# A change to a kernel

A Trainium2 kernel in raw Bass. Each change is traced through the code before it is run; then its result is given, and at the end why.

## The inputs

From the reference program:

~~~python
D_MODEL = 1024
BATCH = 1
SEQ = 512
DEPTH = 2
GRID_W = 64
CTX_LEN = 256
HEAD_DIM = 64
N_HEADS_A = 8
N_KV_A = 2
N_HEADS_B = 8
N_KV_B = 2
BRANCH_WIDTH = 512
CONV_K = 3
WINDOW = 128
Q_BLOCK = 128
N_BRANCH = 3
N_EXPERTS = 16
EXPERT_HIDDEN = 1024
CAPACITY_FACTOR = 2
ROPE_BASE = 10000.0
EPS = 1e-6
NEG_INF = -1e30
KV_A = N_KV_A * HEAD_DIM
KV_B = N_KV_B * HEAD_DIM
KV_END = 2 * KV_A + 2 * KV_B
OFF_QA = KV_END
OFF_QB = OFF_QA + N_HEADS_A * HEAD_DIM
OFF_CONV = OFF_QB + N_HEADS_B * HEAD_DIM
OFF_GATE = OFF_CONV + 3 * BRANCH_WIDTH
PROJ_WIDTH = OFF_GATE + N_BRANCH * D_MODEL
DEPTH_2 = 1
A_HEADS = D_MODEL // (2 * HEAD_DIM)
A_KV_HEADS = max(1, A_HEADS // 4)
A_WINDOW = 128
B_HEADS = D_MODEL // (2 * HEAD_DIM)
B_PATTERNS = ((128, 1), (512, 4), (2048, 16))
BLOCK = 128
ROPE_THETA = 10000.0
NEG = -1e30
A_WIDTH = A_HEADS * HEAD_DIM
A_KV_WIDTH = A_KV_HEADS * HEAD_DIM
B_WIDTH = B_HEADS * HEAD_DIM
MIX_WIDTH = A_WIDTH + B_WIDTH
IN_WIDTH = sum(IN_SPLITS)
def setup_inputs(seed=0):
    out = dict(first_inputs(seed))
    for name, value in second_inputs(seed + 1).items():
        if name != "x":
            out[name + "_2"] = value
    return out
def setup_inputs(seed=0):
    import zlib
    import numpy as np
    out = dict(_drawn_inputs(seed))
    spreads = {}
    factors = {'ctx': 3.119,
     'g_mix': 4.549,
     'g_ffn': 5.887,
     'qg_a': 8.0,
     'kg_a': 8.0,
     'qg_b': 8.0,
     'kg_b': 8.0,
     'sink_b': 8.0,
     'norm_gain_2': 2.706,
     'q_norm_a_2': 8.0,
     'k_norm_a_2': 8.0,
     'sinks_a_2': 8.0,
     'q_norm_b_2': 8.0,
     'k_norm_b_2': 8.0}
    for name, (base, spread) in spreads.items():
        noise = np.random.default_rng([zlib.crc32(name.encode()), seed]).standard_normal(out[name].shape)
        drawn = base * np.exp(spread * noise) if base else spread * noise
        out[name] = __import__('jax').numpy.asarray(drawn.astype(out[name].dtype))
    for name, factor in factors.items():
        out[name] = (out[name] * factor).astype(out[name].dtype)
    return out
~~~

## The kernel

This version passes the check below. Parts that the changes do not touch are left out, as marked.

~~~python
from contextlib import ExitStack
import numpy as np
import concourse.bass as bass
from concourse import mybir
F32 = mybir.dt.float32
ALU = mybir.AluOpType
ACT = mybir.ActivationFunctionType
AX = mybir.AxisListType
P = 128
D = 1024
KD = D // P
NX, NC = 512, 256
NT = NX + NC
DEPTH = 2
HD = 64
# ... lines 16 to 20 left out
CX, CC = 2 * NX // E, 2 * NC // E
SCALE = HD ** -0.5
NEG = -1e30
CH = 256
RING = 6
MORE = 13
KV_END, OFF_QA, OFF_QB, OFF_CONV, OFF_GATE = 512, 512, 1024, 1536, 3072
# ... lines 28 to 34 stand in the diff
PROWS = (80, 92)
M_DIL, M_BAND, M_PREV, M_NEXT = 0, 4 * P, 2 * P, 4 * P
def constants():
    c = np.zeros((P, C_END), np.float32)
    c[:, C_ID:C_ID + P] = np.eye(P)
    for w in range(2):
# ... lines 41 to 51 stand in the diff
        dist = P * b + q - k
        count = ((dist >= 0) & (dist <= 128)) * 1 + ((dist >= 0) & (dist % 4 == 0)) + ((dist >= 0) & (dist % 16 == 0))
        c[:, C_MASK2 + M_DIL + n * P:C_MASK2 + M_DIL + (n + 1) * P] = np.where(
            count > 0, np.log(np.maximum(count, 1)) / SCALE, NEG)
    c[:, C_MASK2 + M_BAND:C_MASK2 + M_BAND + P] = np.where(k > q, 0, NEG)
    c[:, C_MASK2 + M_BAND + P:C_MASK2 + M_BAND + 2 * P] = np.where(k <= q, 0, NEG)
    c[:, C_MASK + M_PREV:C_MASK + M_PREV + P] = np.where(k >= q, 0, NEG)
    c[:, C_MASK + M_NEXT:C_MASK + M_NEXT + P] = np.where(k <= q, 0, NEG)
    c[:, C_IOTA:C_IOTA + NX] = np.arange(NX)
    n4 = HD // 4
    inv = np.float32(10000.0) ** (-np.arange(n4, dtype=np.float32) / np.float32(n4))
    t = np.arange(NX)
    ang = np.concatenate([(t // 64).astype(np.float32)[:, None] * inv, (t % 64).astype(np.float32)[:, None] * inv], 1)
    n2 = HD // 2
    inv2 = np.float32(10000.0) ** (-np.arange(n2, dtype=np.float32) / np.float32(n2))
# ... lines 67 to 75 stand in the diff
        self.sem, self.at = sem, {k: n + 1 for n, k in enumerate(keys)}
        assert len(self.at) == len(keys)
def program(nc, x, c, ctx_in, c_ctx, w_ada, b_ada, g_mix, g_ffn, w_in, qg_a, kg_a, qg_b, kg_b, sink_b, conv_w,
            w_branch, w_out, w_router, w_e_gate, w_e_up, w_e_down, norm_gain_2, w_in_2, q_norm_a_2, k_norm_a_2,
            sinks_a_2, q_norm_b_2, k_norm_b_2, w_out_2, consts, out):
    with ExitStack() as stack:
        def sb(name, shape):
            return stack.enter_context(nc.sbuf_tensor(name, shape, F32))
        def sem(name):
            return stack.enter_context(nc.semaphore(name))
        ps = stack.enter_context(nc.psum_tensor("ps", [P, 8 * 512], F32))
# ... lines 87 to 94 left out
        con = sb("con", [P, C_HELD])
# ... lines 96 to 107 left out
        pr = sb("prob", [P, 4, NT])
# ... lines 109 to 125 left out
        half_rows = nc.dram_tensor("expert_sums_c", (2 * NC, D // 2), F32).ap()
        sums = {"x": nc.dram_tensor("expert_sums_x", (NX, D), F32).ap(), "c": half_rows.rearrange("(t h) f -> t (h f)", h=2)}
        clear = qbuf[:, 0:D]
        sq, rs = sqrs[:, 0:NT], sqrs[:, NT:2 * NT]
        ident = con[:, C_ID:C_ID + P]
        prob, probT = pr[:, 0:2, :], pr[:, 2:4, :]
# ... lines 132 to 138 stand in the diff
            "p (b k a) (g t) -> p b k a g t", b=2, k=2, g=2)
        mrow = [sq[:, n * CH:(n + 1) * CH] for n in (1, 2)]
        mrow2 = sq[:, CH:3 * CH].rearrange("p (w f) -> p w f", w=2)
        macc = [[vbuf[:, 0:D], vbuf[:, D:2 * D]],
                [kbuf[:, 0:D], pr[:].rearrange("p k t -> p (k t)")[:, 0:D]]]
        ADA_GROUPS = [(m, g) for m in range(DEPTH) for g in range(6) if (m, g) >= (0, 2)]
# ... lines 145 to 170 left out
        def four(cols):
            return cols.rearrange("p (k t) -> p k t", k=4)
# ... lines 173 to 175 left out
        weight_sums = [four(b) for b in (kbuf[:, D:D + 512], vbuf[:, 2 * D:2 * D + 512], pr[:].rearrange("p k t -> p (k t)")[:, D:D + 512],
                                         rs[:, 0:512])]
        iota = con[:, C_IOTA:C_IOTA + NX]
        flat = pr[:].rearrange("p k t -> p (k t)")
# ... lines 180 to 209 left out
        wrs = pr[:, 3, 0:2 * KD * E].rearrange("p (w k e) -> p w k e", w=2, k=KD)
        bcol = pr[0:E, 3, 256:258]
        diag = pr[0:E, 3, 288:288 + 2 * E].rearrange("p (w e) -> p w e", w=2)
        brep = pr[:, 3, 320:320 + 6 * E].rearrange("p (t e) -> p t e", t=6)
        rtok = lsum[:, 0, :]
        s_cond = sem("cond_loaded")
        s_ident, s_const, s_param, s_x, s_rope2, s_router, s_out = (sem(n) for n in (
# ... lines 217 to 228 left out
        def units_first(l, br):
            units = []
            streams = [("x", i) for i in range(NX // P)] + ([("c", i) for i in range(NC // P)] if l == 0 else [])
            for st, i in streams:
# ... lines 233 to 243 left out
                for g in range(4):
                    units.append(dict(br=br, q0=q0, t=q0 // P, g=g, heads=(g, 4 + g), kj=br,
                                      segs=segs, lo=lo, hi=hi, tiles=tiles, mask=mask, vcols=(0, HD)))
            return units
        def units_second(br):
            units = []
            for i in range(NX // P):
                a = max(0, i - 1) if br == 0 else 0
                n = (i - a + 1) * P
                for g in range(4):
                    heads = (g, 4 + g) if br == 0 else (2 * g, 2 * g + 1)
                    units.append(dict(br=br, q0=i * P, t=i, g=g, heads=heads, kj=0 if br == 0 else g, segs=[(0, n, a * P)],
                                      lo=0, hi=n, tiles=list(range(a, i + 1)),
                                      mask=M_BAND + 2 * P - n if br == 0 else M_DIL + 4 * P - n,
                                      vcols=(0, HD) if br == 0 else (P + heads[0] * HD, P + heads[1] * HD)))
# ... lines 259 to 278 left out
        def attention_order(l):
            units = UNITS[l]
            n, behind = len(units), TURN_BEHIND[l]
            order, side = [], side_steps(l)
            for s in range(n + 2 + behind):
                p = s - behind
                banks = (len(units[p]["tiles"]) + 1) // 2 if 0 <= p < n else 0
                if s < n:
                    order.append(("S", l, s))
                if p % 4 == 3 and 3 <= p < n:
                    order.append(("Q", l, p // 4))
                if banks:
                    order.append(("T", l, p, 0))
                if side:
                    order += side.pop(0)
                if s < n:
                    order.append(("E", l, s))
                    if s % 4 == 3 and (l, units[s]["br"]) in SINK:
                        order.append(("K", l, s // 4))
                if banks > 1:
                    order.append(("T", l, p, 1))
                if p % 4 == 0 and p >= 4:
                    order.append(("R", l, p // 4 - 1))
                if p >= 2:
                    h, part = (p - 2) // 2, p % 2
                    if h < n // 2:
                        order.append(("V", l, h, part))
                        if part and h % 2:
                            order.append(("O", l, h // 2))
                if banks > 2:
                    order.append(("T", l, p, 2))
# ... lines 310 to 329 stand in the diff
            if l > 0:
                return jobs
            def long(j):
                return {"hsum": 0, "wsum": 0, "gate2": 2}.get(j[0], 1)
            assert not any(j[0] in SHORT for j in jobs)
            groups = [(m, g) for m in range(DEPTH) for g in range(6) if (m, g) >= (0, 2)]
            todo = [("acc",) + group + (q,) for group in groups for q in range(4)]
            count, passed, share = len(todo), 0, sum(map(long, jobs)) - 4
            order, due = [], []
            for j in jobs:
                order.append(j)
                passed += long(j)
                while due and due[0][0] <= passed:
                    order.append(due.pop(0)[1])
                while todo and (count - len(todo)) * share < passed * count:
                    k = todo.pop(0)
                    order.append(k)
# ... lines 347 to 349 left out
            return order + [k for _, k in due]
# ... lines 351 to 377 left out
        def plan_layer(l):
# ... lines 379 to 387 left out
            for at, p in enumerate(pairs):
# ... lines 389 to 407 left out
        def of(*kinds):
            return [j for j in every if j[0] in kinds]
        def event(name, keys):
            return Count(sem(name), keys)
        sq_ready = event("square_ready", [("n", 0, "mix", d) for d in range(KD)] + of("lg") + [("n", 2, "mix", d) for d in range(KD)])
# ... lines 413 to 415 left out
        xw_ready = event("mixed_in", of("wout"))
        rw_ready, diag_ready = event("router_scaled", of("rb")), event("router_bias_diag", of("rb"))
# ... lines 418 to 426 left out
        xT_ready, first_added = event("x_turned", list(range(1, KD, 2))), sem("first_squares_added")
        hs_of = {n: [j for j in PLAN[n] if j[0] == "hs"] for n in range(3)}
        rms_ready = event("root_ready", [("norm", 0, "mix")] + hs_of[0] + [("ss", 0, "x"), ("ss", 0, "c"), ("norm", 1, "mix", 0), ("norm", 1, "mix", NX)]
                          + hs_of[1] + [("ss", 1, "x"), ("norm", 2, "mix")] + hs_of[2])
        hs_number = {j: n for m in range(3) for n, j in enumerate(hs_of[m])}
# ... lines 432 to 437 stand in the diff
        oc_ready = event("conv_ready", of("conv_b"))
        s_ready = event("scores_copied", [j + (a,) for j in of("S") for a in range(2)])
        p_ready = event("exp_ready", [j + (a,) for j in of("E") for a in range(2)])
        sd_ready = event("sink_shifted", of("K"))
        sx_ready = event("sink_exp_ready", of("K"))
        rc_ready = event("row_sum_inverted", of("Q"))
        bank_jobs = [of("T", "R")[r::2] for r in range(2)]
# ... lines 445 to 447 left out
        pv_done = event("values_summed", of("V"))
        oT_ready = event("outT_ready", of("O"))
# ... lines 450 to 458 left out
        token_sums_ready, weight_sums_ready = event("token_sums_ready", of("hsum")), event("weight_sums_ready", of("wsum"))
        seven_full = event("seven_products_full", [j[1:] + (p,) for j in of("gate2") for p in SEVEN])
        first_product = event("first_product_copied", [j[1:] for j in of("gate2")])
        seven_added = event("seven_products_added", [j[1:] + (q,) for j in of("gate2") for q in ("u2", "u3", "22", "21", "12")])
        pair_sigmoid = event("gate_pair_sigmoid", [j[1:] + (q,) for j in of("gate2") for q in ("c", "11", "22", "21", "12")[j[1]:]])
        sig_ready = event("gate_sigmoid", of("gate", "silg"))
        gate_used = event("gate_used", of("branch", "silg"))
        ada_copied = event("modulation_copied", [j for j in of("adf") if j[3] == 3] + of("rsum"))
        ada_done = event("modulation_ready", of("adft", "adag"))
        acc_used = event("modulation_chunk_used", of("acc"))
# ... lines 469 to 473 left out
        tok_ready = event("tok_ready", of("tok"))
# ... lines 475 to 482 left out
        xt_ready, out_added = event("x_in_token_order", of("xt")), event("out_added", of("wt"))
# ... lines 484 to 489 left out
        def first_pieces(i):
# ... lines 491 to 501 left out
            else:
                for n, u in enumerate((12, 13, 14, 17)):
                    put(u, ("back", i, 2 * n), ("back", i, 2 * n + 1))
                for n, u in enumerate((18, 19)):
# ... lines 506 to 523 left out
        for i in range(ROUNDS):
            for u in range(AHEAD if i == 0 else 0, 4 * len(HALF_ORDER)):
# ... lines 526 to 532 left out
                for n, part in enumerate((1, "c") if by_pair else (0, 1, "c")):
# ... lines 534 to 554 left out
        def side_pieces(i):
# ... lines 556 to 562 left out
            else:
                for d, r in enumerate((20, 22, 24, 26, 28, 30, 34, 38)):
# ... lines 565 to 608 left out
        def second_place(r):
# ... lines 610 to 615 left out
            in_turn.append(in_turn.pop(0))
            return in_turn[-1]
        first_turn = [None] * RING + list(FIRST_PLACES)
        def first_place(i):
# ... lines 620 to 622 left out
            first_turn.append(first_turn.pop(0))
# ... lines 624 to 636 left out
        def cols(w, lo, n):
# ... lines 638 to 640 left out
        def plain(w, lo):
            return [((slice(None), 8, slice(None), slice(0, CH)), cols(w, lo, CH))]
        def paired(w, lo, jj):
            hs = [2 * jj, 4 + 2 * jj, 2 * jj + 1, 5 + 2 * jj]
            return [((slice(None), 8, slice(None), slice(n * HD, (n + 1) * HD)), cols(w, lo + h * HD, HD))
                    for n, h in enumerate(hs)]
        def by_heads(w, lo, n, k):
            return [((slice(a * HD, (a + 1) * HD), k, slice(0, 4), slice(0, n)),
                     w[a * 4 * HD:(a + 1) * 4 * HD, lo:lo + n].rearrange("(g d) f -> d g f", d=HD)) for a in range(2)]
# ... lines 650 to 709 left out
        def chunk_dmas(key):
            name, l = key[0], key[1]
            if len(key) == 2:
# ... lines 713 to 715 left out
                if name == "wout2":
                    return by_heads(w_out_2[0], l * CH, CH, 8) + [
                        ((slice(None), 8, slice(4, 8), slice(0, CH)), cols(w_out_2[0, 4 * P:], l * CH, CH))]
                return plain(w_in_2[0], off[name] + l * CH)
            n, wi = key[-1], w_in[l]
            if name in ("adf", "acc"):
                return [((slice(None), 2, slice(None), slice(None)),
# ... lines 723 to 729 left out
            if name == "branch":
                if key[2] < 2:
                    return by_heads(w_branch[l, key[2]], n * CH, CH, 8)
                return [((slice(None), 8, slice(0, 4), slice(0, CH)), cols(w_branch[l, key[2]], n * CH, CH))]
# ... lines 734 to 782 left out
        def qk_dest(l, name):
            if l < 2:
                return {"ka": k3[:, 0, :], "kb": k3[:, 1, :]}.get(name) if name[0] == "k" else o4[:, "ab".index(name[1]), int(name[2]), :]
            return {"ka": k2a, "qa": q2a, "kb": k2b, "qb": q2b}[name[:2]][:, int(name[2:] or 0), :]
# ... lines 787 to 808 left out
        def turned_to(j):
            l, p, b = j[1:]
            n = min(2, len(UNITS[l][p]["tiles"]) - 2 * b)
            to = exps_of(l, p)[:, p // 2 % 2, 2 * b:2 * b + n, :, p % 2, :]
# ... lines 813 to 823 left out
        def _(pe):
# ... lines 825 to 839 left out
            def begin(key, slot=None):
                if slot is None:
                    slot, turn[0] = turn[0], (turn[0] + 1) % 3
                if slot == 2 and in_banks[0]:
                    for r in range(2):
                        pe.wait_ge(tb_done[r].sem, bank_at[r])
                    in_banks[0] = False
                n = used[slot]
                used[slot] += 1
                job[key] = [slot, n, None]
                if n:
                    pe.wait_ge(free[slot], n)
                return BANK[slot]
            def part(mm, key):
                slot = job[key][0]
                parts[slot] += 1
                mm.then_inc(full[slot], 1)
                job[key][2] = parts[slot]
# ... lines 858 to 871 left out
            def need(ev, key):
                pe.wait_ge(ev.sem, ev.at[key])
            seen_h = set()
            def product(key, ph, lhs, rhs, w, nk):
                b = begin(key)
# ... lines 877 to 887 left out
            def seven_products(j):
# ... lines 889 to 893 left out
                a = begin(j)
                b = a + 512
                c = begin(j + ("c",), HEAD_SUMS if l == 0 or j[3] % 2 else SIDE)
# ... lines 897 to 904 left out
                def context(m):
                    if m == 0:
                        begin(j + ("x",), SIDE)
# ... lines 908 to 929 left out
            def run(j):
                kind, l = j[0], j[1]
                if kind == "side":
# ... lines 933 to 935 left out
                    if q == 0:
                        if key[0] == "conv_c" and m == 0 and a == 0 or key == ("silg", 2, 4):
                            pe.wait_ge(free[HEAD_SUMS], used[HEAD_SUMS])
                        begin(key, SIDE)
# ... lines 940 to 946 left out
                elif kind == "nc":
                    pe.wait_ge(part_added.sem, part_added.at[NX])
                    b = begin(("norm", 1, "mix", NX))
                    part(pe.matmul(ps[:, b:b + NC], ones[:, :], h3[:, 0, NX:NT], start=True, stop=True), ("norm", 1, "mix", NX))
                elif kind == "xt":
                    t, h = j[2:]
                    b = begin(j, SIDE)
# ... lines 954 to 956 left out
                elif kind == "wt":
# ... lines 958 to 961 left out
                    b = begin(j)
# ... lines 963 to 967 left out
                elif kind in ("conv_c", "conv_x", "hsum", "wsum") or kind == "silg" and j in job:
                    pass
                elif kind == "gate2":
                    seven_products(j)
                elif kind in ("qk", "conv_b", "gate", "silg", "branch", "wout"):
# ... lines 973 to 983 left out
                    elif kind == "wout":
# ... lines 985 to 987 left out
                        b = begin(j)
# ... lines 989 to 994 left out
                elif kind == "v":
# ... lines 996 to 998 left out
                    b = begin(j)
# ... lines 1000 to 1005 left out
                elif kind == "adf":
                    g, q = j[2:]
                    if q == 0:
                        pe.wait_ge(sil_ready, 1)
                        begin(j[:3], HEAD_SUMS)
# ... lines 1011 to 1019 left out
                elif kind == "adft":
                    need(ada_copied, ("adf",) + j[1:] + (3,))
                    b = begin(j)
                    for h in range(2):
                        mm = pe.matmul(ps[:, b + 8 * h:b + 8 * (h + 1)], mrow[j[2]][:, h * P:(h + 1) * P], con[:, C_PICK:C_PICK + 8],
                                       start=True, stop=True)
                    part(mm, j)
                elif kind == "ns":
                    pe.wait_ge(first_added, 1)
                    b = begin(("norm", 0, "mix"))
# ... lines 1030 to 1032 left out
                elif kind == "pv":
                    pe.wait_ge(s_param[l], PARAM_DMAS[l] * 16)
                    b = begin(j)
# ... lines 1036 to 1039 left out
                elif kind == "rsum":
                    need(acc_used, ("acc",) + j[1:] + (3,))
                    b = begin(j)
# ... lines 1043 to 1047 left out
                elif kind == "adag":
                    need(ada_copied, ("rsum",) + j[1:])
                    b = begin(j)
                    for w in range(2):
                        for h in range(2):
                            o = b + 8 * w + 4 * h
                            mm = pe.matmul(ps[:, o:o + 4], mrow2[:, w, h * P:(h + 1) * P], con[:, C_PICK:C_PICK + 8:2],
                                           start=True, stop=True)
                    part(mm, j)
                elif kind == "rb":
                    pe.wait_ge(s_router, 16 * (l + 1))
                    need(ada_done, ("adag", l, SH2 // 8))
                    b = begin(j)
# ... lines 1061 to 1063 left out
                elif kind == "rr":
                    need(diag_ready, ("rb", l))
                    b = begin(j)
# ... lines 1067 to 1069 left out
                elif kind == "lg":
                    d, st = j[2:]
                    slot = HEAD_SUMS if st == "x" else SIDE
                    if d == 0:
                        begin(("lg", l, st), slot)
# ... lines 1075 to 1081 left out
                elif kind == "ss":
                    t0, t1 = TILES_OF[j[2]]
                    need(acc_ready, j[1:])
                    b = begin(j)
# ... lines 1086 to 1089 left out
                elif kind == "lt":
                    t0, t1 = TILES_OF[j[2]]
                    need(lgT_ready, j[1:])
                    b = begin(j)
# ... lines 1094 to 1097 left out
                elif kind == "tok":
                    t = j[2]
                    b = begin(j, 2 if j == LAST_CTX else None)
# ... lines 1101 to 1103 left out
                elif kind == "affT":
                    t0, t1 = TILES_OF[j[2]]
                    b = begin(j, 0 if j[2] == "c" else None)
# ... lines 1107 to 1113 left out
                elif kind == "chosen":
                    need(picked, j[1:])
                    b = begin(j)
                    mm = spread_ranks(b, j[2])
                    part(mm, j)
                elif kind == "hs":
                    if j == hs_of[0][0]:
                        pe.wait_ge(s_const, 16)
                    need(qsq_ready, ("qk",) + j[1:])
                    b = begin(j, HEAD_SUMS)
                    for a, e in halves(width(*j[1:])):
# ... lines 1125 to 1135 stand in the diff
                    if first_of_branch(l, j[2]):
                        need(q_ready, last_rot(l, u["br"]))
                    b = [begin(j + (a,), a) for a in range(2)]
                    for n, (c0, w, k0) in enumerate(u["segs"]):
                        for a in range(2):
                            r = slice(a * HD, (a + 1) * HD)
# ... lines 1142 to 1145 left out
                elif kind == "T":
# ... lines 1147 to 1150 left out
                    for n, m in enumerate(range(2 * j[3], min(2 * j[3] + 2, len(u["tiles"])))):
# ... lines 1152 to 1161 left out
                elif kind == "V":
# ... lines 1163 to 1181 left out
                    for g, m, a in steps[cut:] if late else steps[:cut]:
                        r = slice(a * HD, (a + 1) * HD)
# ... lines 1184 to 1187 left out
                        mm = pe.matmul(out_, v(tiles[m], col), exp_, start=m == 0, stop=m == len(tiles) - 1,
                                       tile_position=(0, a * HD))
                    mm.then_inc(pv_done.sem, 1)
            def experts_first():
# ... lines 1192 to 1320 left out
                b = begin(("nsum", 1))
# ... lines 1322 to 1324 left out
                b = begin(("norm", 1, "mix", 0))
# ... lines 1326 to 1330 left out
            def experts_second():
# ... lines 1332 to 1370 left out
                def first_raw(d):
                    if d == 0:
                        begin(RAW[0])
                        begin(("norm", 2, "mix"))
# ... lines 1375 to 1386 left out
                for step in PAIR_STEPS:
# ... lines 1388 to 1402 left out
                    for h in range(2):
                        for e in range(2):
                            s0 = pair * P + e * CX
                            to = ps[e * CX:(e + 1) * CX, b + h * 512:b + (h + 1) * 512]
                            if slot == IN_XT:
                                to = to.rearrange("p (h f) -> p h f", h=2)
                            mm = pe.matmul(to, lhs[:, k, s0:s0 + CX], second_weights(slot, e, h),
# ... lines 1410 to 1414 left out
            pe.wait_ge(s_ident, 16)
            pe.wait_ge(s_cond, 32)
            b = begin(("cond", 0))
            part(pe.transpose(ps[:, b:b + 2 * KD], cond, ident[0:2 * KD, 0:2 * KD]), ("cond", 0))
            pe.wait_ge(s_x, 32)
            for d in range(KD):
                b = begin(("xT", d))
# ... lines 1422 to 1436 left out
        def _(sp):
            def load(n):
                slot = chunk_at[n][0]
                if chunk_prev[n] is not None:
                    done, value = chunk_end[chunk_prev[n]]
                    sp.wait_ge(done, value)
                if RING <= n - LOOPC[0] < RING + len(FIRST_PLACES):
                    done, value = chunk_end[LOOPC[0] - 1]
                    sp.wait_ge(done, value)
                    if slot == RING:
                        sp.wait_ge(rows_written[0, "x"], 64)
                        sp.wait_ge(rows_written[0, "c"], 32)
                elif second_first.get(slot) != n:
                    pass
                elif slot == IN_XT:
                    sp.wait_ge(hpre.sem, hpre.at[1, "mix", KD - 1, NX])
                elif slot == IN_KQ or slot == GAPS:
                    sp.wait_ge(acc_ready.sem, acc_ready.at[1, "x"])
                elif slot == MIDDLE - 1:
                    sp.wait_ge(xw_ready.sem, xw_ready.at["wout", 1, KD - 1, "x"])
                elif slot == MIDDLE:
                    sp.wait_ge(rows_written[1, "x"], 64)
                elif MIDDLE < slot <= SCRATCH:
                    sp.wait_ge(chosen_ready.sem, chosen_ready.at[1, "x"])
                    sp.wait_ge(rows_landed[1, "x"], 32)
                elif slot >= RING:
                    sp.wait_ge(gate_used.sem, gate_used.at["branch", 1, 1, KD - 1])
                for at, src in chunks[n]:
# ... lines 1465 to 1467 left out
                        rows, k, ks, cs = at
                        dst = ring3(slot, k)[rows, ks, cs]
                    sp.dma_start(dst, src).then_inc(w_full[slot], 16)
            def write_rows(l, st, a, e):
                for t in range(a, e):
# ... lines 1473 to 1484 stand in the diff
            write_rows(0, "x", 0, 2)
            load(LOOPC[0] + 3)
            write_rows(0, "x", 2, 4)
            load(LOOPC[0] + 4)
            load(LOOPC[0] + 5)
# ... lines 1490 to 1503 left out
            for j in of("wt"):
                m, t = j[2:]
                sp.wait_ge(out_added.sem, out_added.at[j])
                sp.dma_start(out[0, t * P:(t + 1) * P, m * CH:(m + 1) * CH], xtok[t][:, m, :]).then_inc(s_out, 16)
            sp.wait_ge(s_out, 16 * len(of("wt")))
        @block.gpsimd
        def _(pool):
# ... lines 1511 to 1520 left out
            def add_rows(i):
                if i == 0:
                    pool.wait_ge(s_zeroed, 16 * NT // P)
                for pair in range(2):
                    pool.wait_ge(first_out.sem, first_out.at[i, pair])
                    for e in range(2):
                        n = QUAD * i + 2 * pair + e
                        own = slice(e * CX, (e + 1) * CX)
                        pool.indirect_dma_start(sums["x"], bass.IndirectOffsetOnAxis(slots[0:CX, 0, n:n + 1], 0),
# ... lines 1530 to 1535 left out
            def bring_back():
                for t in range(NT // P):
                    st, r = ("x", t * P) if t < NX // P else ("c", t * P - NX)
                    pool.dma_start(back[t], sums[st][r:r + P, :]).then_inc(s_back, 16)
# ... lines 1540 to 1543 left out
            pool.wait_ge(q_ready.sem, q_ready.at["rot", 0, "ka"])
            for t in range(NT // P):
                st, r = ("x", t * P) if t < NX // P else ("c", t * P - NX)
                pool.dma_start(sums[st][r:r + P, :], clear).then_inc(s_zeroed, 16)
            for l in range(DEPTH):
                if l == 1:
                    pool.wait_ge(oT_ready.sem, oT_ready.at["O", 1, 2 * TILES[1] - 1])
                    pool.dma_start(con[:, C_COS:C_HELD], consts[:, C_COS2:C_END]).then_inc(s_rope2, 16)
                    pool.dma_start(con[:, C_MASK:C_MASK + 6 * P], consts[:, C_MASK2:C_COS2]).then_inc(s_rope2, 16)
# ... lines 1553 to 1573 left out
        class Engine:
            def __init__(self, eng, step_sem):
                self.eng, self.step, self.n, self.phases = eng, step_sem, 0, 0
            def do(self, ins, ev=None, key=None):
                if ev is None:
                    self.n += 1
                    ins.then_inc(self.step, 1)
                    self.eng.wait_ge(self.step, self.n)
                else:
                    ins.then_inc(ev.sem, 1)
                    self.eng.wait_ge(ev.sem, ev.at[key])
            def need(self, ev, key):
                self.eng.wait_ge(ev.sem, ev.at[key])
            def read(self, key):
                slot, _, value = job[key]
                self.eng.wait_ge(full[slot], value)
                return BANK[slot]
            def release(self, key):
                self.eng.sem_inc(free[job[key][0]], 1)
# ... lines 1593 to 1597 left out
        def _(act):
# ... lines 1599 to 1606 left out
            for d in range(KD):
                if d % 2:
                    A.need(xT_ready, d)
                else:
                    b = A.read(("xT", d))
                    A.do(sc.copy(xT[:, d, :], ps[:, b:b + NT]))
                    A.release(("xT", d))
                A.do(func(h3[:, d, :], xT[:, d, :], ACT.Square), sq_ready, ("n", 0, "mix", d))
            last_rs = [None]
            def root(to, key, w, n):
                b = A.read(key)
                A.do(func(to[:, 0:w], ps[:, b:b + w], ACT.Sqrt, bias=epsn[:, n == D:(n == D) + 1]), rms_ready, key)
                A.release(key)
# ... lines 1620 to 1638 left out
            def token_tile(j):
# ... lines 1640 to 1643 left out
                A.release(j)
            def run(j):
                kind, l = j[0], j[1]
                if kind == "adf" and j[3] == 3:
                    b = A.read(j[:3])
                    A.do(sc.copy(mrow[j[2]], ps[:, b:b + CH]), ada_copied, j)
                    A.release(j[:3])
                elif kind == "ns":
                    root(rs, ("norm", 0, "mix"), NT, D)
                elif kind == "nc":
# ... lines 1654 to 1656 left out
                    A.release(key)
                    norm((1, "mix"), NT, [(NX, NT)])
                elif kind == "rsum":
# ... lines 1660 to 1662 left out
                    A.release(j)
                    group_turned.append(("adag",) + j[1:])
                elif kind == "qk":
                    w = width(l, j[2])
                    n = hs_number[("hs",) + j[1:]]
                    b = A.read(j)
                    if n >= 2:
                        A.read(hs_of[l][n - 2])
                    elif l > 0:
                        A.read(("affT", l - 1, "x"))
# ... lines 1673 to 1678 stand in the diff
                        A.need(qn_ready, hs_of[l][n - 2])
                    elif n == 0:
                        A.need(*last_rs[0])
                    root(roots[n % 2], j, width(*j[1:]), HD)
                elif kind == "v":
                    b = A.read(j)
# ... lines 1685 to 1689 left out
                    A.release(j)
                elif kind == "conv_c":
# ... lines 1692 to 1697 left out
                    A.release(j)
# ... lines 1699 to 1706 left out
                elif kind == "ss":
# ... lines 1708 to 1711 left out
                    A.release(("lg", l, st))
                    b = A.read(j)
                    sums = ps[:, b:b + 2 * (t1 - t0)].rearrange("p (t z) -> p t z", z=2)[:, :, 0]
                    A.do(func(rtok[:, t0:t1], sums, ACT.Sqrt, bias=epsn[:, 1:2]), rms_ready, j)
                    A.release(j)
# ... lines 1717 to 1722 left out
                elif kind == "gate2":
# ... lines 1724 to 1728 left out
                    if l == 0:
# ... lines 1730 to 1732 left out
                        A.release(j + ("x",))
# ... lines 1734 to 1739 left out
                elif kind in ("gate", "silg"):
# ... lines 1741 to 1753 left out
                    if kind == "gate":
                        A.release(j)
# ... lines 1756 to 1776 left out
                elif kind == "xt":
# ... lines 1778 to 1780 left out
                    A.release(j)
                elif kind == "O":
                    last_rs[0] = (oT_ready, j)
            def experts_first():
                def taken(p):
# ... lines 1786 to 1788 left out
                    if kind == "in":
                        for w_, (a, e) in enumerate(((0, 2 * P), (2 * P, 3 * P))[0:2 if i else 1]):
# ... lines 1791 to 1862 left out
                A.release(("nsum", 1))
# ... lines 1864 to 1923 left out
        def _(dve):
# ... lines 1925 to 1928 left out
            V.do(v.memset(epsn[:, 0:1], HD * EPS))
# ... lines 1930 to 1932 left out
            def params(l):
                b = V.read(("pv", l))
                V.do(v.tensor_copy(pv[:, l, 0:PROWS[l]], ps[:, b:b + PROWS[l]]))
                V.release(("pv", l))
                V.do(v.tensor_scalar(pv[:, l, PQK:PQK + 4], pv[:, l, PQK:PQK + 4], HD ** 0.5, None, ALU.mult))
# ... lines 1938 to 1942 left out
            V.release(("cond", 0))
            def turned_x(d):
                b = V.read(("xT", d))
                V.do(v.tensor_copy(xT[:, d, :], ps[:, b:b + NT]), xT_ready, d)
                V.release(("xT", d))
# ... lines 1948 to 1977 left out
            def modulation_group(j):
# ... lines 1979 to 1988 left out
                V.release(j)
                for m, (sc_, gain_at) in enumerate(((SC1, PG_MIX), (SC2, PG_FFN))):
# ... lines 1991 to 1994 left out
            def modulation_first(j):
# ... lines 1996 to 2005 left out
                V.release(j)
# ... lines 2007 to 2013 left out
            def run(j):
                kind, l = j[0], j[1]
                w = width(l, j[2] if kind in ("qk", "hs") else "")
# ... lines 2017 to 2035 left out
                elif kind == "pv":
# ... lines 2037 to 2039 left out
                    V.do(v.tensor_scalar(pv[:, 1, PEXTRA + 8:PEXTRA + 12], pv[:, 1, PEXTRA + 8:PEXTRA + 12], HD ** 0.5, None, ALU.mult))
                    V.do(v.tensor_scalar(nsink[:, :, :], sinks[:, :, :], -1.0, None, ALU.mult))
                    V.do(v.tensor_scalar(amp4[:, 2, 0, :, 0], pv[:, 1, PEXTRA:PEXTRA + KD], D ** 0.5, None, ALU.mult), amp_ready, (2, 0))
                elif kind == "qk":
                    b = V.read(j)
                    if j in RAW:
                        V.do(v.tensor_tensor(qk_dest(*j[1:])[:, 0:w], ps[:, b:b + w], rsn, ALU.mult), raw_scaled, j)
                    else:
                        V.need(qsq_ready, j)
                        V.do(v.tensor_copy(qk_dest(*j[1:])[:, 0:w], ps[:, b:b + w]))
                    V.release(j)
                    if j == RAW[0]:
                        for d in range(KD):
                            V.do(v.tensor_tensor(h3[:, d, 0:NX], m3[:, d, 0:NX], rsn, ALU.mult), h_ready, (2, "mix", d, 0))
                elif kind == "hs":
                    V.need(rms_ready, j)
                    root = roots[hs_number[j] % 2]
                    V.do(v.reciprocal(root[:, 0:w], root[:, 0:w]))
# ... lines 2058 to 2070 stand in the diff
                    a, e = ((0, 512), (512, NT))[half]
                    u, y = conv_u, q3[:, m]
                    tap = [pv[:, l, PCONV + 4 * t + m:PCONV + 4 * t + m + 1] for t in range(3)]
                    if (l, m, half) == (0, 0, 0):
                        dve.wait_ge(s_zeroed, 16 * NT // P)
                    V.need(cg_ready, ("conv_c", l, m, half))
                    b = V.read(j)
                    V.do(v.tensor_tensor(u[:, a:e], u[:, a:e], ps[:, b:b + e - a], ALU.mult))
                    V.release(j)
# ... lines 2080 to 2087 left out
                elif kind == "conv_b":
# ... lines 2089 to 2091 left out
                    V.release(j)
# ... lines 2093 to 2112 left out
                elif kind == "gate2":
# ... lines 2114 to 2125 left out
                    V.release(j)
                    V.need(seven_full, j[1:] + ("p3",))
                    V.do(v.tensor_tensor(c12, c12, third, ALU.add), seven_added, j[1:] + ("12",))
                    V.release(j + ("c",))
                elif kind == "branch":
# ... lines 2131 to 2137 left out
                    if br == 2:
                        V.do(v.tensor_tensor(m3[:, d, 0:w], g, ps[:, b:b + w], ALU.mult), gate_used, j)
                        V.release(j)
                    else:
                        V.do(v.tensor_tensor(g, g, ps[:, b:b + w], ALU.mult))
                        V.release(j)
                        V.do(v.tensor_tensor(m3[:, d, 0:w], m3[:, d, 0:w], g, ALU.add), gate_used, j)
                elif kind == "silg":
# ... lines 2146 to 2150 left out
                    V.release(j)
                elif kind == "rb":
# ... lines 2153 to 2161 left out
                    V.release(j)
                    V.do(v.tensor_scalar(diag[:, 0, :], ident[0:E, 0:E], bcol[:, 0:1], None, ALU.mult))
                    V.do(v.tensor_scalar(diag[:, 1, :], ident[0:E, 0:E], bcol[:, 1:2], None, ALU.mult), diag_ready, j)
                elif kind == "rr":
                    b = V.read(j)
                    for n, (t0, t1) in enumerate(((0, 4), (4, 6))):
                        V.do(v.tensor_copy(brep[:, t0:t1, :],
                                           ps[:, b + n * E:b + (n + 1) * E].unsqueeze(1).broadcast_to([P, t1 - t0, E])))
                    V.release(j)
# ... lines 2171 to 2182 left out
                elif kind == "wout":
# ... lines 2184 to 2188 left out
                    V.release(j)
# ... lines 2190 to 2195 left out
                elif kind == "affT":
# ... lines 2197 to 2200 left out
                    V.release(j)
# ... lines 2202 to 2207 left out
                elif kind == "wt":
# ... lines 2209 to 2213 left out
                    V.release(j)
                elif kind == "S":
# ... lines 2216 to 2221 left out
                    for a in range(2):
# ... lines 2223 to 2225 left out
                        else:
                            mask = con[:, C_MASK + u["mask"]:C_MASK + u["mask"] + wd]
# ... lines 2228 to 2231 left out
                        V.release(j + (a,))
# ... lines 2233 to 2236 left out
                elif kind == "Q":
# ... lines 2238 to 2245 left out
                    V.do(v.tensor_scalar(sq[:, 0:NX].rearrange("p (c d) -> p c d", d=HD),
                                         rden[:, :].unsqueeze(2).broadcast_to([P, HEADS, HD]), 0.5 if l == 2 else 1.0, None, ALU.mult),
# ... lines 2248 to 2261 left out
                elif kind == "O":
# ... lines 2263 to 2265 left out
                    sums = ps[:, b:b + 512].rearrange("p (k t) -> p k t", k=4)
                    tt = slice(t * P, (t + 1) * P)
                    if l < 2:
                        V.need(tb_done[bank_of["R", l, j[2]]], ("R", l, j[2]))
                        V.do(v.tensor_tensor(o4[:, br, :, tt], rden_t, sums, ALU.mult), oT_ready, j)
                    else:
                        V.do(v.tensor_tensor(o2[:, 4 * br:4 * br + 4, tt], sg2[:, 4 * br:4 * br + 4, tt], sums, ALU.mult), oT_ready, j)
# ... lines 2273 to 2302 left out
            def choose(l, st, b):
                cap, lo, n = (CX, 0, 8) if st == "x" else (CC, 8, 4)
                z = P // cap
                for h in range(z):
                    r = slice(h * cap, (h + 1) * cap)
# ... lines 2308 to 2311 left out
                elif l == 0:
                    for h in range(2):
                        r = slice(h * CC, (h + 1) * CC)
                        V.do(v.tensor_scalar(slots[r, 1, :], ps[r, b:b + E], 2.0, float(h), ALU.mult, ALU.add))
                        for e in range(2):
                            r = slice((2 * e + h) * CC, (2 * e + h + 1) * CC)
                            V.do(v.tensor_copy(gates_c[r, :], ps[r, b + E:b + 2 * E].rearrange("p (m z) -> p m z", z=2)[:, :, e]))
                if (l, st) != (0, "c"):
                    V.release(("chosen", l, st))
                V.do(v.tensor_copy(idx[:, lo:lo + n], chosen[:, 0, lo:lo + n]), chosen_ready, (l, st))
            def affinities(j):
# ... lines 2323 to 2328 left out
                V.release(j)
# ... lines 2330 to 2477 left out
~~~

## The check

Each version is built for the chip and then run in the instruction-level simulator with its race detector on. The run must end, and the outputs must be finite and agree with the reference within bounds. A version can fail by a data race, a semaphore race, a deadlock, NaN or inf, wrong values, a read of memory that it has not written, or a refusal by the build. The simulator fills memory that was never written with NaN and refuses most reads of bytes that still belong to an earlier tile.

## Change 1, to the kernel above

~~~diff
--- before.py
+++ after.py
@@ -28,7 +28,7 @@
 Q2A, K2A, G2A, Q2B, K2B, V2B, G2B, W2 = 0, 512, 768, 1280, 1792, 2304, 2816, 3328
 PB_ADA, PG_MIX, PG_FFN, PCONV, PQK, PEXTRA = 0, 48, 56, 64, 76, 80
 SH1, SC1, GT1, SH2, SC2, GT2 = (8 * j for j in range(6))
-C_ID, C_PICK, C_ROT, C_HEAD, C_MASK, C_IOTA = 0, 128, 136, 264, 392, 392 + 7 * P
+C_ID, C_PICK, C_HEAD, C_MASK, C_IOTA = 0, 128, 136, 264, 264 + 7 * P
 C_COS = C_IOTA + NX
 C_SIN, C_HELD = C_COS + NX, C_COS + 2 * NX
 C_MASK2, C_COS2, C_SIN2, C_END = C_HELD, C_HELD + 6 * P, C_HELD + 6 * P + NX, C_HELD + 6 * P + 2 * NX
@@ -41,11 +41,7 @@
         for r in range(4):
             c[32 * r + w, C_PICK + 2 * r + w] = 1.0
     for f in range(P):
-        h, r = f // HD * HD, f % HD
-        if r < HD // 2:
-            c[h + r + HD // 2, C_ROT + f] = -1.0
-        else:
-            c[h + r - HD // 2, C_ROT + f] = 1.0
+        h = f // HD * HD
         c[h:h + HD, C_HEAD + f] = 1.0
     q, k = np.arange(P)[:, None], np.arange(P)[None, :]
     for n, b in enumerate((2, 2, 1, 0)):
@@ -67,9 +63,9 @@
     ang2 = t.astype(np.float32)[:, None] * inv2
     for f in range(P):
         c[f, C_COS:C_COS + NX] = np.cos(ang[:, f % n2])
-        c[f, C_SIN:C_SIN + NX] = np.sin(ang[:, f % n2])
+        c[f, C_SIN:C_SIN + NX] = np.sin(ang[:, f % n2]) * (-1 if f % HD < n2 else 1)
         c[f, C_COS2:C_COS2 + NX] = np.cos(ang2[:, f % n2])
-        c[f, C_SIN2:C_SIN2 + NX] = np.sin(ang2[:, f % n2])
+        c[f, C_SIN2:C_SIN2 + NX] = np.sin(ang2[:, f % n2]) * (-1 if f % HD < n2 else 1)
     return c
 class Count:
     def __init__(self, sem, keys):
@@ -132,7 +128,8 @@
         cond = pr[0:2 * KD, 2, 0:P]
         roots = [rs, pr[:, 1, :]]
         squares = [sq, pr[:, 2, :]]
-        turn_term = pr[:, 0, 0:NX]
+        turn_terms = [[pr[:, n, 0:NX].rearrange("p (c f) -> p c f", c=2) for n in (0, 3)]] * 2
+        turn_terms.append([pr[:, 0, 0:NX].rearrange("p (c f) -> p c f", c=2), pr[:, 0:2, NX:NT]])
         rsn = pr[:, 3, 0:NX]
         conv_u = vbuf[:, 2 * D - NX:2 * D + NC]
         turned_band = hT[:].rearrange("p (k t) -> p k t", k=KD)[:, :, NX:NT].rearrange(
@@ -310,20 +307,23 @@
             assert not side
             return order
         def pipelined(l, jobs):
-            order, sums, rots = [], [], []
+            order, sums, rots, swaps = [], [], [], []
             for j in jobs:
                 order.append(j)
+                if swaps:
+                    order.append(("swap",) + swaps.pop(0))
                 while len(rots) > (0 if j[0] == "v" and l < 2 else 1):
                     order.append(rots.pop(0))
                 if sums:
                     t = sums.pop(0)
                     order.append(("hs",) + t)
                     rots.append(("rot",) + t)
+                    swaps.append(t)
                 if j[0] == "qk":
                     sums.append(j[1:])
-            order += rots
+            order += [("swap",) + t for t in swaps] + rots
             for t in sums:
-                order += [("hs",) + t, ("rot",) + t]
+                order += [("hs",) + t, ("swap",) + t, ("rot",) + t]
             return order
         SHORT = ("rb", "rr", "lg")
         def with_modulation(l, jobs):
@@ -432,6 +432,9 @@
         qsq_ready = event("head_square_ready", of("qk"))
         qn_ready = event("head_normed", of("hs"))
         q_ready = event("head_rotated", of("rot"))
+        s_swapped = sem("head_halves_swapped")
+        rots = of("rot")
+        rot_number = {j[1:]: n for n, j in enumerate(rots)}
         v_ready = event("values_ready", of("v"))
         cg_ready = event("conv_gate_copied", of("conv_c"))
         cu_used = event("conv_input_used", of("conv_taps"))
@@ -1125,11 +1128,8 @@
                         mm = pe.matmul(ps[:, b + a:b + e], con[:, C_HEAD:C_HEAD + P], squares[hs_number[j] % 2][:, a:e],
                                        start=True, stop=True)
                     part(mm, j)
-                elif kind == "rot":
-                    need(qn_ready, ("hs",) + j[1:])
-                    b = begin(j)
-                    part(pe.matmul(ps[:, b:b + NX], con[:, C_ROT:C_ROT + P], qk_dest(*j[1:])[:, 0:NX],
-                                   start=True, stop=True), j)
+                elif kind in ("swap", "rot"):
+                    pass
                 elif kind == "S":
                     u = UNITS[l][j[2]]
                     q, k, _ = attn_bufs(l, u["br"])
@@ -1473,12 +1473,12 @@
                     r = (t - TILES_OF[st][0]) * P
                     sp.wait_ge(tok_ready.sem, tok_ready.at["tok", l, t])
                     sp.dma_start(rows[l, st][r:r + P, :], token_rows[l][:, t, :]).then_inc(rows_written[l, st], 16)
-            sp.dma_start(con[:, 0:C_ROT], consts[:, 0:C_ROT]).then_inc(s_ident, 16)
+            sp.dma_start(con[:, 0:C_HEAD], consts[:, 0:C_HEAD]).then_inc(s_ident, 16)
             sp.dma_start(tok[:, 0:4, :], x[0].rearrange("(t p) d -> p t d", p=P)).then_inc(s_x, 16)
             sp.dma_start(tok[:, 4:6, :], ctx_in[0].rearrange("(t p) d -> p t d", p=P)).then_inc(s_x, 16)
             for n in range(RING + 4):
                 load(n)
-            sp.dma_start(con[:, C_ROT:C_HELD], consts[:, C_ROT:C_HELD]).then_inc(s_const, 16)
+            sp.dma_start(con[:, C_HEAD:C_HELD], consts[:, C_HEAD:C_HELD]).then_inc(s_const, 16)
             end = RING + 4
             for n in range(end, LOOPC[0] + 3):
                 load(n)
@@ -1673,6 +1673,15 @@
                     if j in RAW:
                         A.need(raw_scaled, j)
                     A.do(func(squares[n % 2][:, 0:w], qk_dest(*j[1:])[:, 0:w] if j in RAW else ps[:, b:b + w], ACT.Square), qsq_ready, j)
+                elif kind == "swap":
+                    n = rot_number[j[1:]]
+                    A.need(qn_ready, ("hs",) + j[1:])
+                    if n >= 2:
+                        A.need(q_ready, rots[n - 2])
+                    t = qk_dest(*j[1:])[:, 0:NX].rearrange("p (c f) -> p c f", c=2)
+                    for r in range(0, P, HD // 2):
+                        to, at = slice(r, r + HD // 2), r + HD // 2 if r % HD == 0 else r - HD // 2
+                        act.dma_start(turn_terms[l][n % 2][to], t[at:at + HD // 2]).then_inc(s_swapped, 16)
                 elif kind == "hs":
                     n = hs_number[j]
                     if n >= 2:
@@ -2058,13 +2067,15 @@
                     t = qk_dest(*j[1:])[:, 0:w]
                     V.do(v.scalar_tensor_tensor(t, t, gain_col(*j[1:]), root[:, 0:w], ALU.mult, ALU.mult), qn_ready, j)
                 elif kind == "rot":
-                    t = qk_dest(*j[1:])[:, 0:NX]
+                    def halved(cols):
+                        return cols.rearrange("p (c f) -> p c f", c=2)
+                    t, n = halved(qk_dest(*j[1:])[:, 0:NX]), rot_number[j[1:]]
+                    turn_term = turn_terms[l][n % 2]
                     if j[1:] == (0, "ka"):
                         dve.wait_ge(s_const, 16)
-                    b = V.read(j)
-                    V.do(v.tensor_tensor(turn_term, ps[:, b:b + NX], con[:, C_SIN:C_SIN + NX], ALU.mult))
-                    V.release(j)
-                    V.do(v.tensor_tensor(t, t, con[:, C_COS:C_COS + NX], ALU.mult))
+                    dve.wait_ge(s_swapped, 16 * (P // (HD // 2)) * (n + 1))
+                    V.do(v.tensor_tensor(turn_term, turn_term, halved(con[:, C_SIN:C_SIN + NX]), ALU.mult))
+                    V.do(v.tensor_tensor(t, t, halved(con[:, C_COS:C_COS + NX]), ALU.mult))
                     V.do(v.tensor_tensor(t, t, turn_term, ALU.add), q_ready, j)
                 elif kind == "conv_x":
                     m, half = j[2:]
~~~

### Trace

1. Hunks in order.
 - Constants: `C_ROT` removed; `C_HEAD` 136, `C_MASK` 264, `C_IOTA` 264+7P.
 - `constants()`: rotation matrix removed; `C_SIN` and `C_SIN2` get a minus sign where `f % HD < n2`.
 - Buffers: `turn_term` becomes `turn_terms[l][n % 2]`: `pr[:,0,0:512]` and `pr[:,3,0:512]` for layers 0 and 1; `pr[:,0,0:512]` and `pr[:,0:2,512:768]` for layer 2.
 - `pipelined`: a `swap` job between `hs` and `rot`.
 - Events: one semaphore `s_swapped`, the list `rots`, the map `rot_number`.
 - PE: the rotation matmul and its bank are gone; `swap` and `rot` do nothing.
 - SP: the two constant loads split at `C_HEAD`.
 - ACT: `swap` issues four DMAs, each +16 on `s_swapped`.
 - DVE: `rot` waits on `s_swapped`, then multiply, multiply, add over `[P,2,256]` views.

2. Constants layout. PICK 128..136, HEAD 136..264, MASK 264..1160, IOTA from 1160. `C_COS`, `C_HELD` and `C_MASK2` derive from these. The loads `0:C_HEAD` and `C_HEAD:C_HELD` cover everything once. `C_HEAD` is first read by `hs`, behind `pe.wait_ge(s_const, 16)` for the first one. No gap or overlap.

3. Rotation arithmetic. The old matrix gave output f (r < 32) the value -t[h+r+32], and for r >= 32 +t[h+r-32]. Now r = 0: `to` 0:32, `at` 32. r = 32: `at` 0. r = 64: `at` 96. r = 96: `at` 64. The sign sits in the sine, negative for f % 64 < 32. Both sine tables are changed, and layer 2's table arrives through `consts[:, C_COS2:C_END]`. The product equals the old one.

4. Shapes. `t[at:at+32]` is [32,2,256] and the destination in layer 0 is [32,2,256] with a contiguous 512 columns. `pr[:, 0:2, NX:NT]` is [P,2,256] with a step of 768 inside the partition. Partitions stay in dim 0, and both sides are SBUF, so the DMA is legal. The DVE operands all start at partition 0. Nothing here is refused.

5. Does the new storage meet other tenants? `rsn` is `pr[:,3,0:NX]` in layer 2, which is why that layer takes `pr[:,0:2,512:768]` instead. `roots[1]` is `pr[:,1,:]`, but layer 2's destinations and `rsn` are 512 wide, so its columns 512..767 look unused. In layers 0 and 1, `pr[:,3]` columns 0..415 also hold `wrs`, `bcol`, `diag`, `brep`. These belong to `rb` and `rr`; `assert not any(j[0] in SHORT for j in jobs)` keeps them out of layer 0's `dense` list. The router load's issue line and layer 1's exact placement are left out, so this remains undecided by the printed code.

6. Job order from `pipelined`, with qk0, qk1, ...:
 - qk0 adds sums=[0].
 - qk1 then hs0; rots=[0], swaps=[0].
 - qk2, swap0 (one rot is allowed to stay), hs1; rots=[0,1], swaps=[1].
 - qk3, swap1, rot0, hs2.
 - qk4, swap2, rot1, hs3.
 At the tail the remaining swaps precede the remaining rots, and a leftover sum gives hs, swap, rot. A `v` job in layers 0 and 1 flushes rots after the pending swap was emitted. Every rot follows its own swap.

7. Could this order lock up? swap n needs `qn_ready` of hs n, earlier in DVE's order. For n >= 2 it needs `q_ready` of rot n-2: swap2 needs rot0, which stands before it. rot n on DVE needs swap n from ACT, earlier in the list. No cycle appears. The PE no longer holds a bank for rot, and `begin`/`release` were removed as a pair.

8. Reuse of the term buffer. swap2 writes `turn_terms[l][0]`; `A.need(q_ready, rots[0])` holds it until rot0's last add, which read that buffer. swap3 is held by rot1. This protects the storage.

9. Does `s_swapped` identify whose DMAs have landed? swap0 issues four DMAs, 4 x 16 = 64. rot0 executes `dve.wait_ge(s_swapped, 16 * (P // (HD // 2)) * (n + 1))` = 64. rot1 waits 128, rot2 192.
 What holds swap1 behind swap0's completion? For n = 1 the `n >= 2` branch is skipped. The remaining wait is `A.need(qn_ready, ("hs",) + j[1:])` for hs1. DVE runs hs1 before rot0 by step 6, so that value comes without DVE having waited on `s_swapped`. ACT itself never waits on `s_swapped`; between swap0 and swap1 it handles hs1's root and qk3's square, and neither depends on swap0's data.
 Thus ACT may issue swap1's four DMAs while swap0's four are in flight. Eight DMAs, 128 possible increments, and DVE's wait for 64.

10. Could being on one queue save it? The Trainium skill's page "DMA: Bandwidth & Descriptors" says completion is not FIFO per issuing engine, and that two in-flight DMAs sharing one semaphore can let a wait pass on the later one's increments. Three swap0 DMAs (48) plus one swap1 DMA (16) reach 64 with a quarter of swap0 missing. The wait can be met by different increments.

11. A middle trip: swap5 needs `q_ready` of rot3, hence s_swapped >= 256 was seen. rot4 then waits 320 while swap4 and swap5 may both be in flight: hs5 stands before rot4 in DVE's order. The overlap recurs on steady trips. The last pair of layer 2 has it too, since both its swaps can precede both its rots. With waits that hold, only two swaps are ever outstanding, but two are enough.

12. Consequence in data: with an early pass, rot0 reads `turn_terms[0][0]` in place while a DMA may still write it, and `t` is overwritten while a DMA still reads it. Those would be data races downstream of the same defect. The printed original waits behave differently: `s_x` is waited at its full 32, `s_ident` and `s_const` are separate, `s_zeroed` is waited at 16 * NT // P in full. The new semaphore is waited at intermediate values with later increments already possible.

13. Weighing. Layout, signs, shapes, buffer reuse and job order hold. The undecided place is `pr[:,3]` against router data. The first fault met is layer 0's first rot: its wait for 64 is not ordered against swap1's increments. A race-aware simulator should flag the semaphore there, before any value goes wrong; a data race report is the less likely label for the same spot. The forecast is a semaphore race on `s_swapped`.

Verdict before the run: it fails with a semaphore race (chance of passing: 12 in 100).

### Result

The version failed with a semaphore race.

~~~text
SemaphoreRace: DVE (I-15273) waits for semaphore $162 head_halves_swapped >= 64, which can be met by Activation (I-11872) (incremented it to 16), Activation (I-11873) (incremented it to 32), Activation (I-11874) (incremented it to 48), Activation (I-11875) (incremented it to 64) and also by Activation (I-11874) (incremented it to 48), Activation (I-11875) (incremented it to 64), Activation (I-11885) (incremented it to 80), Activation (I-11886) (incremented it to 96): on hardware the wait may pass after either.
~~~

## Trying a fix

Step 9 found this. The DVE wait I-15273 for 64 on `head_halves_swapped` counts I-11872 to I-11875, swap0's four DMAs; I-11885 and I-11886, which carry the count to 80 and 96, match swap1. Each of the two outstanding swaps needs its own semaphore.

~~~diff
--- before.py
+++ after.py
@@ -433,5 +433,5 @@
         qn_ready = event("head_normed", of("hs"))
         q_ready = event("head_rotated", of("rot"))
-        s_swapped = sem("head_halves_swapped")
+        s_swapped = [sem(f"head_halves_swapped{n}") for n in range(2)]
         rots = of("rot")
         rot_number = {j[1:]: n for n, j in enumerate(rots)}
@@ -1682,5 +1682,5 @@
                     for r in range(0, P, HD // 2):
                         to, at = slice(r, r + HD // 2), r + HD // 2 if r % HD == 0 else r - HD // 2
-                        act.dma_start(turn_terms[l][n % 2][to], t[at:at + HD // 2]).then_inc(s_swapped, 16)
+                        act.dma_start(turn_terms[l][n % 2][to], t[at:at + HD // 2]).then_inc(s_swapped[n % 2], 16)
                 elif kind == "hs":
                     n = hs_number[j]
@@ -2074,5 +2074,5 @@
                     if j[1:] == (0, "ka"):
                         dve.wait_ge(s_const, 16)
-                    dve.wait_ge(s_swapped, 16 * (P // (HD // 2)) * (n + 1))
+                    dve.wait_ge(s_swapped[n % 2], 16 * (P // (HD // 2)) * (n // 2 + 1))
                     V.do(v.tensor_tensor(turn_term, turn_term, halved(con[:, C_SIN:C_SIN + NX]), ALU.mult))
                     V.do(v.tensor_tensor(t, t, halved(con[:, C_COS:C_COS + NX]), ALU.mult))
~~~

Swap n+2, the next user of a semaphore, waits for `q_ready` of rot n, which follows rot n's wait, so its increments come after that wait. The counts are 64 per trip: 64, 64, 128, 128. One more semaphore is taken, and $162 leaves likely room. The main remaining risk is `pr[:,3]` against router data or `probT`, whose full order is not printed. A pass is more likely than not. Chance of passing: 77 in 100.

The patched version passed the check.

The run confirms that the `s_swapped` race is gone and that the outputs agree; the patched version was not run on a chip. It bears out no hunk alone. The patch cures the fault: each wait counts one parity's DMAs. It adds no wait and gives up no overlap, because the two term buffers limit the swaps in flight to two; the price is one more semaphore.

## Why change 1 failed

The deciding rule is that an increment which a wait does not count must be ordered after that wait, or after the increments that it does count. Swap 1's were ordered after neither. The Trainium skill's "DMA: Bandwidth & Descriptors" gives the chip's side: completion is not FIFO per issuing engine. Before the change the PE's product was handed over through a bank, with `V.read(j)` and `V.release(j)`. A chip could multiply half-written terms in `turn_term`, or overwrite `t` while a DMA still reads it (not run).

The trace in hindsight. The forecast was right, by the real cause; step 9 decided it. Step 10's example, three DMAs of one swap and one of the other, is a different mix from the message's two and two, and the message does not list it. Step 5 left `pr[:,3]` against the router data undecided because lines were left out. The patched version keeps that storage and passed, so the simulator found no fault there. Step 12's data races would follow from the same early wait, and the patched version does not have them.

To carry over. When groups of DMAs share one counting semaphore, check whether the next group's increments are ordered after the consumer's wait for the earlier group, or after the increments which that wait counts. If they are ordered after neither, an intermediate count does not say which DMAs landed, even when they come from one issuing engine.
